# A change to a kernel

A Trainium2 kernel in Tile for eight cores. Each change is traced through the code before it is run; then its result is given, and at the end why.

## The inputs

From the reference program:

~~~python
D_MODEL = 1024
BATCH = 1
SEQ = 1024
DEPTH = 1
PLE_DIM = 256
MIX_WIDTH = D_MODEL
POOL_WIDTH = MIX_WIDTH // 2
POOL_WINDOWS = (2, 4, 8, 16)
N_POOL_GROUPS = len(POOL_WINDOWS)
POOL_GROUP = POOL_WIDTH // N_POOL_GROUPS
HEAD_DIM = 64
ATTN_WIDTH = MIX_WIDTH - POOL_WIDTH
N_Q_HEADS = ATTN_WIDTH // HEAD_DIM
N_KV_HEADS = 2
GQA_GROUP = N_Q_HEADS // N_KV_HEADS
KV_WIDTH = N_KV_HEADS * HEAD_DIM
IN_WIDTH = POOL_WIDTH + ATTN_WIDTH + 2 * KV_WIDTH
WINDOW = 128
BLOCK = 128
D_FF = 4 * D_MODEL
LN_EPS = 1e-5
DEEPNORM_ALPHA = (2 * DEPTH) ** 0.25
DEEPNORM_BETA = (8 * DEPTH) ** -0.25
NEG_INF = -1e30
kernel_name = "hymba_pool_swa_deepnorm_layer"
_drawn_inputs = setup_float32
def setup_float32(seed: int = 0) -> dict:
    key = jax.random.key(0)
    ks = jax.random.split(key, 16)
    f32 = jnp.float32
    def nrm(k, shape, std):
        return jax.random.normal(k, shape, f32) * std
    return {
        "x": nrm(ks[0], (BATCH, SEQ, D_MODEL), 1.0),
        "p": nrm(ks[1], (DEPTH, BATCH, SEQ, PLE_DIM), 1.0),
        "w_in": nrm(ks[2], (DEPTH, D_MODEL, IN_WIDTH), D_MODEL ** -0.5),
        "w_pool": nrm(ks[3], (DEPTH, N_POOL_GROUPS, POOL_GROUP, POOL_GROUP), POOL_GROUP ** -0.5),
        "pool_scale": 1.0 + nrm(ks[4], (DEPTH, POOL_WIDTH), 0.1),
        "attn_sinks": nrm(ks[5], (DEPTH, N_Q_HEADS), 0.5),
        "w_out": nrm(ks[6], (DEPTH, MIX_WIDTH, D_MODEL), MIX_WIDTH ** -0.5 * DEEPNORM_BETA),
        "ln1_g": 1.0 + nrm(ks[7], (DEPTH, D_MODEL), 0.05),
        "ln1_b": nrm(ks[8], (DEPTH, D_MODEL), 0.02),
        "w_ff1": nrm(ks[9], (DEPTH, D_MODEL, D_FF), D_MODEL ** -0.5),
        "w_ff2": nrm(ks[10], (DEPTH, D_FF, D_MODEL), D_FF ** -0.5 * DEEPNORM_BETA),
        "ln2_g": 1.0 + nrm(ks[11], (DEPTH, D_MODEL), 0.05),
        "ln2_b": nrm(ks[12], (DEPTH, D_MODEL), 0.02),
        "w_ple": nrm(ks[13], (DEPTH, PLE_DIM, D_MODEL), PLE_DIM ** -0.5),
        "w_ple_gate": nrm(ks[14], (DEPTH, D_MODEL, D_MODEL), D_MODEL ** -0.5),
        "b_ple_gate": nrm(ks[15], (DEPTH, D_MODEL), 0.02),
    }
def setup_float32(seed=0):
    import zlib
    import numpy as np
    out = dict(_drawn_inputs(seed))
    spreads = {}
    factors = {'attn_sinks': 8.0, 'ln1_b': 3.163, 'ln2_b': 3.22, 'b_ple_gate': 8.0}
    for name, (base, spread) in spreads.items():
        noise = np.random.default_rng([zlib.crc32(name.encode()), seed]).standard_normal(out[name].shape)
        drawn = base * np.exp(spread * noise) if base else spread * noise
        out[name] = __import__('jax').numpy.asarray(drawn.astype(out[name].dtype))
    for name, factor in factors.items():
        out[name] = (out[name] * factor).astype(out[name].dtype)
    return out
def setup_inputs():
    return {k: jnp.asarray(v).astype(jnp.bfloat16) for k, v in setup_float32(0).items()}
~~~

## The kernel

This version passes the check below. Lines that stand in the diff are not repeated here, as marked.

~~~python
import contextlib
import numpy as np
import concourse.bass as bass
from concourse import mybir
from concourse.libnrt import (
    PhysicalAddress,
    get_dma_mask_from_physical,
    logical_to_physical_core_id,
)
BF = mybir.dt.bfloat16
F32 = mybir.dt.float32
ALU = mybir.AluOpType
ACTF = mybir.ActivationFunctionType
AX = mybir.AxisListType
ENG = mybir.EngineType
ALPHA = 2.0 ** 0.25
EPS = 1e-5
WINDOWS = (2, 4, 8, 16)
BIG = 1.0e32
def input_shard_spec():
    return {
        "p": (None, None, ("core_a", "core_b", "hbm"), None),
        "w_ff1": (None, None, "hbm"),
        "w_ff2": (None, "hbm", None),
    }
def _tables():
    q = np.arange(128)[:, None]
    k = np.arange(256)[None, :]
# ... lines 29 to 42 stand in the diff
            t1[r, :, 256 + 128 * g : 384 + 128 * g] = own
            if r:
                dh = np.arange(128)[None, :] + 16 - np.arange(16)[:, None]
                t1[r, 0:16, 768 + 128 * g : 896 + 128 * g] = dh < w
    return t1, rec
def kernel(tc, ins, outs):
    import ml_dtypes
    nc = tc.nc
    out = outs[0]
    x = ins["x"][0]
    groups = [list(range(8))]
    t1, rec = _tables()
    t1_d = nc.inline_tensor(t1.astype(ml_dtypes.bfloat16), name="band_tab")
    rec_d = nc.inline_tensor(rec, name="rec_tab")
    id_d = nc.inline_tensor(np.eye(128).astype(ml_dtypes.bfloat16), name="ident_tab")
    with (
        tc.tile_pool(name="w", bufs=1) as wp,
        tc.tile_pool(name="a", bufs=1) as ap_,
        tc.tile_pool(name="ps", bufs=8, space=bass.MemoryType.PSUM) as pp,
# ... lines 62 to 73 stand in the diff
        wsrc = ins["w_in"][0].rearrange("(k p) n -> p k n", p=128)
# ... lines 75 to 115 stand in the diff
        w1 = []
        for i in range(4):
            t = wp.tile([128, 2, 2048], BF, name=f"w1_{i}")
            nc.sync.dma_start(t[:], w1s[:, 2 * i : 2 * i + 2, :])
            w1.append(t)
        wpl = wp.tile([128, 2, 1024], BF, name="wpl")
        nc.sync.dma_start(wpl[:], ins["w_ple"][0].rearrange("(k p) n -> p k n", p=128))
        w2s = ins["w_ff2"][0].rearrange("(k p) n -> p k n", p=128)
        w2 = []
        for i in range(4):
            t = wp.tile([128, 16, 256], BF, name=f"w2_{i}")
# ... lines 127 to 174 stand in the diff
            for a in range(2):
                j = 2 * jj + a
                for k in range(8):
                    nc.tensor.matmul(
                        bkq[:, a, :], wq[:, k, 128 * j : 128 * j + 128], xT[:, k, 128:256],
# ... lines 180 to 191 stand in the diff
        PT = [fb([128, 2, 2, 2, 128], BF, f"PT{jj}") for jj in range(2)]
        scs = []
        for j in range(4):
            sc = bank((128, 2, 256), F32, "sc")
            for g in range(2):
                nc.tensor.matmul(
                    sc[:, g, :], sid[:, 2 * j + g, :], dmt, start=(g == 0), stop=False, skip_group_check=True
# ... lines 199 to 242 stand in the diff
        for k in range(8):
            nc.tensor.matmul(bu[:], xT[:, k, 128:256], wu[:, k, :], start=(k == 0), stop=(k == 7))
# ... lines 245 to 252 stand in the diff
            nc.tensor.matmul(bd[:, g, :], ur[:, cs], tab[:, 256 + 128 * g : 384 + 128 * g], start=True, stop=False)
# ... lines 254 to 273 stand in the diff
            nc.vector.tensor_sub(A[:], st[:, 1, :], m2[:])
            nc.scalar.activation(A[:], A[:], ACTF.Ln, bias=epst[:])
            nc.scalar.activation(A[:], A[:], ACTF.Exp, scale=-0.5)
            for b in range(2):
                nc.vector.tensor_sub(
                    t[:, 4 * b : 4 * b + 4, :], rs[:, 4 * b : 4 * b + 4, 0, :], st[:, 0:1, :].broadcast_to([128, 4, n])
                )
            return A
        rs1 = sb([128, 8, 2, 128], BF, "rs1")
        for b in range(4):
            yo = bank((128, 2, 128), F32, "yo")
            for n in range(2):
                d = 2 * b + n
                for i in range(8):
                    src, w = (mixA, wo[1]) if i < 4 else (mixP, wo[0])
                    nc.tensor.matmul(
                        yo[:, n, :], w[:, i % 4, 128 * d : 128 * d + 128], src[:, i % 4, :],
                        start=(i == 0), stop=(i == 7),
                    )
            nc.vector.scalar_tensor_tensor(
                rs1[:, 2 * b : 2 * b + 2, 0, :], xT[:, 2 * b : 2 * b + 2, 128:256], ALPHA, yo[:],
# ... lines 295 to 305 stand in the diff
                h1[:, k, :], tb1[:, k, :], vT[:, k : k + 1], vT[:, 8 + k : 9 + k], op0=ALU.mult, op1=ALU.add
            )
# ... lines 308 to 314 stand in the diff
                    me = int(arm) % 128
                    peer = PhysicalAddress.from_phys(me ^ 1)
                    cc.remote_dma(
                        dst, src, remote_sem=sem, pid=peer.pnc, routing_id=peer.rid,
                        dma_engine_mask=get_dma_mask_from_physical(me, me ^ 1),
                    )
                cc.wait_inc(sem, 16, acquire=[dst])
            pair_send(hP[:], h1[:], cc.sems[0])
# ... lines 323 to 349 stand in the diff
                for d in range(4):
                    dd = 4 * c + d
                    for k in range(2):
                        nc.tensor.matmul(
                            bp[:, d, :], wpl[:, k, 128 * dd : 128 * dd + 128], pT[:, k, :],
                            start=(k == 0), stop=(k == 1),
# ... lines 356 to 430 stand in the diff
                    r = lg % 8
                    tgt = logical_to_physical_core_id(lg - r, arm.node_id_4, trn_type="TRN2")
                    if r:
                        dst = PhysicalAddress.from_phys(tgt)
                        assert dst.rid == arm.pa.rid
# ... lines 436 to 453 stand in the diff
~~~

## The check

Each version is built for the chip and then run in the instruction-level simulator with its race detector on. The run must end, and the outputs must be finite and agree with the reference within bounds. A version can fail by a data race, a semaphore race, a deadlock, NaN or inf, wrong values, a read of memory that it has not written, or a refusal by the build. The simulator fills memory that was never written with NaN and refuses most reads of bytes that still belong to an earlier tile. Tile gives a tile its slot at its first write; tiles of one tag take their slots in the order in which the code first writes them, while other ready work may be reordered; a deadlock over slots is found when the kernel is built.

## Change 1, to the kernel above

~~~diff
--- before.py
+++ after.py
@@ -29,14 +29,14 @@
     dist = (q + 128 - k).astype(np.float64)
     ok = (dist >= 0) & (dist < 128)
     t1 = np.zeros((8, 128, 1280), np.float64)
-    rec = np.zeros((8, 4, 128), np.float32)
+    rec = np.zeros((8, 64), np.float32)
     for r in range(8):
         pos = r * 128 - 128 + k
         t1[r, :, 0:256] = np.where(ok & (pos >= 0), dist, BIG)
         t = r * 128 + np.arange(128)
         for g, w in enumerate(WINDOWS):
             cnt = np.minimum(t + 1, w)
-            rec[r, g, :] = 1.0 / cnt
+            rec[r, 16 * g : 16 * g + 16] = 1.0 / cnt[:16]
             d = np.arange(128)[None, :] - np.arange(128)[:, None]
             own = ((d >= 0) & (d < w)).astype(np.float64)
             own[np.arange(128), np.arange(128)] -= cnt
@@ -62,12 +62,16 @@
         contextlib.ExitStack() as fstack,
     ):
         fp_ = fstack.enter_context(tc.tile_pool(name="f", bufs=1))
+        lp_ = fstack.enter_context(tc.tile_pool(name="l", bufs=1))
         def fb(shape, dt, name):
             return fp_.tile(shape, dt, name=name)
         def sb(shape, dt, name):
             return ap_.tile(shape, dt, name=name)
         def bank(shape=(128, 512), dt=F32, name="bk"):
             return pp.tile(list(shape), dt, name=name, tag="bk")
+        sched = fstack.enter_context(
+            tc.manual_schedule(engines={ENG.PE, ENG.Activation, ENG.DVE})
+        )
         nc.scalar.preload_act_table_set("natural_log_exp_and_others")
         ident = sb([128, 128], BF, "ident")
         nc.scalar.dma_start(ident[:], id_d[:, :])
@@ -75,41 +79,39 @@
         wkv = fb([128, 8, 256], BF, "wkv")
         nc.sync.dma_start(wkv[:], wsrc[:, :, 1024:1280])
         sp_pid = nc.sync.partition_id()
-        ac_pid = nc.scalar.partition_id()
         po_pid = nc.gpsimd.partition_id()
         xo = fb([128, 1024], BF, "xo")
         xh = fb([128, 1024], BF, "xh")
         nc.sync.dma_start(xo[:], x[bass.ds(sp_pid * 128, 128), :])
         nc.sync.dma_start(xh[:], x[bass.ds(((sp_pid + 7) % 8) * 128, 128), :])
-        tab = fb([128, 1280], BF, "tab")
-        nc.scalar.dma_start(tab[:], t1_d[bass.ds(ac_pid, 1), :, :].squeeze(0))
-        dmt = tab[:, 0:256]
         wq = fb([128, 8, 512], BF, "wq")
         nc.sync.dma_start(wq[:], wsrc[:, :, 512:1024])
+        tab = fb([128, 1280], BF, "tab")
+        nc.sync.dma_start(tab[:], t1_d[bass.ds(sp_pid, 1), :, :].squeeze(0))
+        dmt = tab[:, 0:256]
         wu = fb([128, 8, 512], BF, "wu")
         nc.sync.dma_start(wu[:], wsrc[:, :, 0:512])
         kTp = fb([128, 2, 2, 256], BF, "kTp")
         nc.gpsimd.memset(kTp[:], 0.0)
         sink16 = sb([128, 8], BF, "sink16")
         nc.gpsimd.dma_start(sink16[:], ins["attn_sinks"][0].partition_broadcast(128))
-        vrow = fb([44, 128], BF, "vrow")
-        for i, n in enumerate(["ln1_g", "ln1_b", "ln2_g", "ln2_b", "b_ple_gate"]):
+        vrow = fb([36, 128], BF, "vrow")
+        for i, n in enumerate(["ln1_g", "ln1_b", "ln2_g", "ln2_b"]):
             nc.gpsimd.dma_start(vrow[8 * i : 8 * i + 8, :], ins[n][0].rearrange("(k p) -> k p", p=128))
-        nc.gpsimd.dma_start(vrow[40:44, :], ins["pool_scale"][0].rearrange("(k p) -> k p", p=128))
-        rect = sb([128, 4, 128], F32, "rect")
+        nc.gpsimd.dma_start(vrow[32:36, :], ins["pool_scale"][0].rearrange("(k p) -> k p", p=128))
+        rec16 = fb([128, 4, 16], F32, "rec16")
         nc.gpsimd.dma_start(
-            rect[:].rearrange("p g t -> p (g t)"),
-            rec_d[bass.ds(po_pid, 1), :, :].rearrange("a g t -> (a g t)").partition_broadcast(128),
+            rec16[:].rearrange("p g t -> p (g t)"),
+            rec_d[bass.ds(po_pid, 1), :].squeeze(0).partition_broadcast(128),
         )
+        brow = sb([1, 1024], BF, "brow")
+        nc.gpsimd.dma_start(brow[:], ins["b_ple_gate"][:, :])
         prow = sb([128, 256], BF, "prow")
         nc.gpsimd.dma_start(prow[:], ins["p"][0, 0])
         wpool = wp.tile([128, 4, 128], BF, name="wpool")
         nc.sync.dma_start(wpool[:], ins["w_pool"][0].rearrange("g c d -> c g d"))
         wos = ins["w_out"][0]
-        wo = []
-        for i in range(2):
-            t = wp.tile([128, 4, 1024], BF, name=f"wo{i}")
-            wo.append(t)
+        wo = [wp.tile([128, 4, 1024], BF, name=f"wo{i}") for i in range(2)]
         for i in (1, 0):
             nc.sync.dma_start(wo[i][:], wos[512 * i : 512 * i + 512, :].rearrange("(k p) n -> p k n", p=128))
         w1s = ins["w_ff1"][0].rearrange("(k p) n -> p k n", p=128)
@@ -127,48 +129,65 @@
             nc.sync.dma_start(t[:], w2s[:, :, 256 * i : 256 * i + 256])
             w2.append(t)
         wg = wp.tile([128, 8, 1024], BF, name="wg")
-        wgs = ins["w_ple_gate"][0].rearrange("(k p) n -> p k n", p=128)
-        nc.sync.dma_start(wg[:], wgs)
-        sid = fb([128, 8, 128], BF, "sid")
-        for h in range(8):
-            nc.vector.tensor_scalar_mul(sid[:, h, :], ident[:], -(2.0 ** -(h + 1)))
+        nc.sync.dma_start(wg[:], ins["w_ple_gate"][0].rearrange("(k p) n -> p k n", p=128))
+        zz = sb([128, 512], BF, "zz")
+        nc.vector.memset(zz[:], 0.0)
+        def warm(n):
+            wk = bank(name="wk")
+            for _ in range(n):
+                nc.tensor.matmul(wk[:], zz[:, 0:128], zz[:], start=True, stop=True)
+        warm(9)
         ones = sb([128, 128], BF, "ones")
         nc.gpsimd.memset(ones[:], 1.0 / 1024.0)
         epst = sb([128, 1], F32, "epst")
         nc.gpsimd.memset(epst[:], EPS)
+        one1 = sb([1, 64], BF, "one1")
+        nc.gpsimd.memset(one1[:], 1.0)
+        rect = fb([128, 4, 128], F32, "rect")
+        for g in range(4):
+            nc.gpsimd.memset(rect[:, g, :], 1.0 / WINDOWS[g])
+        nc.gpsimd.tensor_copy(rect[:, :, 0:16], rec16[:])
         gat = sb([128, 7, 1024], BF, "gat")
         nc.gpsimd.memset(gat[:], 0.0)
+        wks = fb([128, 8, 128], BF, "wks")
+        nc.vector.tensor_copy(wks[:, :, 0:64], wkv[:, :, 64:128])
+        nc.vector.tensor_copy(wks[:, :, 64:128], wkv[:, :, 0:64])
+        sid = fb([128, 8, 128], BF, "sid")
+        for h in range(8):
+            nc.vector.tensor_scalar_mul(sid[:, h, :], ident[:], -(2.0 ** -(h + 1)))
         xT = sb([128, 8, 256], BF, "xT")
-        for half, src in ((1, xo), (0, xh)):
+        vt = fb([128, 2, 128], BF, "vt")
+        bkv = bank((128, 2, 128), F32, "bkv")
+        bkk = bank((128, 2, 256), F32, "bkk")
+        def xpose(half, src):
             tp = bank((128, 8, 128), BF, "tp")
             for k in range(8):
                 nc.tensor.transpose(tp[:, k, :], src[:, 128 * k : 128 * k + 128], ident[:])
             nc.vector.tensor_copy(xT[:, 0:4, 128 * half : 128 * half + 128], tp[:, 0:4, :])
             nc.scalar.activation(xT[:, 4:8, 128 * half : 128 * half + 128], tp[:, 4:8, :], ACTF.Copy)
-        wks = fb([128, 8, 128], BF, "wks")
-        nc.vector.tensor_copy(wks[:, :, 0:64], wkv[:, :, 64:128])
-        nc.vector.tensor_copy(wks[:, :, 64:128], wkv[:, :, 0:64])
-        bkk = bank((128, 2, 256), F32, "bkk")
-        for k in range(8):
-            nc.tensor.matmul(bkk[:, 0, :], wkv[:, k, 0:128], xT[:, k, :], start=(k == 0), stop=(k == 7))
-        for k in range(8):
-            nc.tensor.matmul(bkk[:, 1, :], wks[:, k, :], xT[:, k, :], start=(k == 0), stop=(k == 7))
-        nc.vector.tensor_copy(kTp[0:64, :, 0, :], bkk[0:64, :, :])
-        nc.scalar.activation(kTp[64:128, 1, 1, :], bkk[64:128, 0, :], ACTF.Copy)
-        nc.scalar.activation(kTp[64:128, 0, 1, :], bkk[64:128, 1, :], ACTF.Copy)
-        vt = fb([128, 2, 128], BF, "vt")
-        bkv = bank((128, 2, 128), F32, "bkv")
-        for h in range(2):
+        def vproj(h):
             for k in range(8):
                 nc.tensor.matmul(
                     bkv[:, h, :], xT[:, k, 128 * h : 128 * h + 128], wkv[:, k, 128:256],
                     start=(k == 0), stop=(k == 7),
                 )
+        xpose(1, xo)
+        xpose(0, xh)
+        vproj(1)
+        for a in range(2):
+            for k in range(8):
+                nc.tensor.matmul(
+                    bkk[:, a, :], wks[:, k, :] if a else wkv[:, k, 0:128], xT[:, k, :], start=(k == 0), stop=(k == 7)
+                )
+        vproj(0)
+        nc.vector.tensor_copy(kTp[0:64, :, 0, :], bkk[0:64, :, :])
+        nc.scalar.activation(kTp[64:128, 1, 1, :], bkk[64:128, 0, :], ACTF.Copy)
+        nc.scalar.activation(kTp[64:128, 0, 1, :], bkk[64:128, 1, :], ACTF.Copy)
         nc.vector.tensor_copy(vt[:], bkv[:])
-        vT = sb([128, 44], F32, "vT")
-        tpv = bank((128, 44), BF, "tpv")
-        nc.tensor.transpose(tpv[:], vrow[:], ident[0:44, 0:44])
-        nc.vector.tensor_copy(vT[:], tpv[:])
+        sk = sb([128, 4, 2], F32, "sk")
+        nc.vector.tensor_copy(sk[:], sink16[:].rearrange("p (j g) -> p j g", g=2))
+        nsk = sb([128, 4, 2], F32, "nsk")
+        nc.vector.tensor_scalar_mul(nsk[:], sk[:], -1.0)
         qT = fb([128, 4, 128], BF, "qT")
         for jj in range(2):
             bkq = bank((128, 2, 128), F32, "bkq")
@@ -180,12 +199,8 @@
                         start=(k == 0), stop=(k == 7),
                     )
             nc.scalar.activation(qT[:, 2 * jj : 2 * jj + 2, :], bkq[:], ACTF.Copy, scale=0.125)
-        sk = sb([128, 4, 2], F32, "sk")
-        nc.vector.tensor_copy(sk[:], sink16[:].rearrange("p (j g) -> p j g", g=2))
-        nsk = sb([128, 4, 2], F32, "nsk")
-        nc.vector.tensor_scalar_mul(nsk[:], sk[:], -1.0)
         nm = sb([128, 4, 2], F32, "nm")
-        P = fb([128, 4, 2, 256], BF, "P")
+        P = [fb([128, 2, 2, 256], BF, f"P{jj}") for jj in range(2)]
         den = sb([128, 4, 2], F32, "den")
         snk = sb([128, 4, 2], F32, "snk")
         rinv = sb([128, 4, 2], F32, "rinv")
@@ -199,44 +214,6 @@
                 )
             nc.tensor.matmul(sc[:], qT[:, j, :], kTp[:, j // 2], start=False, stop=True, skip_group_check=True)
             scs.append(sc)
-        for jj in range(2):
-            js = slice(2 * jj, 2 * jj + 2)
-            for j in (2 * jj, 2 * jj + 1):
-                nc.vector.tensor_reduce(nm[:, j, :], scs[j][:], axis=AX.X, op=ALU.max, negate=True)
-            nc.vector.tensor_tensor(nm[:, js, :], nm[:, js, :], nsk[:, js, :], op=ALU.min)
-            nc.vector.tensor_add(snk[:, js, :], sk[:, js, :], nm[:, js, :])
-            for j in (2 * jj, 2 * jj + 1):
-                for g in range(2):
-                    nc.scalar.activation(
-                        P[:, j, g, :], scs[j][:, g, :], ACTF.Exp, bias=nm[:, j, g : g + 1],
-                        accum_out=den[:, j, g : g + 1],
-                    )
-            nc.scalar.activation(snk[:, js, :], snk[:, js, :], ACTF.Exp)
-            nc.vector.tensor_add(den[:, js, :], den[:, js, :], snk[:, js, :])
-            nc.vector.reciprocal(rinv[:, js, :], den[:, js, :])
-            for j in (2 * jj, 2 * jj + 1):
-                for g in range(2):
-                    nc.vector.tensor_scalar_mul(P[:, j, g, :], P[:, j, g, :], rinv[:, j, g : g + 1])
-            tp = bank((128, 2, 2, 2, 128), BF, "tpP")
-            for h in range(2):
-                for g in range(2):
-                    for a in range(2):
-                        nc.tensor.transpose(
-                            tp[:, h, g, a, :], P[:, 2 * jj + a, g, 128 * h : 128 * h + 128], ident[:]
-                        )
-            nc.vector.tensor_copy(PT[jj][:, 0], tp[:, 0])
-            nc.scalar.activation(PT[jj][:, 1], tp[:, 1], ACTF.Copy)
-        mixA = sb([128, 4, 128], BF, "mixA")
-        mixP = sb([128, 4, 128], BF, "mixP")
-        for jj in range(2):
-            av = bank((128, 2, 128), F32, "av")
-            for g in range(2):
-                sl = slice(64 * g, 64 * g + 64)
-                for h in range(2):
-                    nc.tensor.matmul(
-                        av[sl], vt[:, h, 64 * jj : 64 * jj + 64], PT[jj][:, h, g], start=(h == 0), stop=(h == 1),
-                    )
-            nc.scalar.activation(mixA[:, 2 * jj : 2 * jj + 2, :], av[:], ACTF.Copy)
         ur = fb([128, 512], BF, "ur")
         uh = fb([16, 512], BF, "uh")
         bu = bank((128, 512), F32, "bu")
@@ -245,8 +222,53 @@
         buh = bank((16, 512), F32, "buh")
         for k in range(8):
             nc.tensor.matmul(buh[:], xT[:, k, 112:128], wu[:, k, :], start=(k == 0), stop=(k == 7))
+        def smax_a(jj):
+            js = slice(2 * jj, 2 * jj + 2)
+            for j in (2 * jj, 2 * jj + 1):
+                nc.vector.tensor_reduce(nm[:, j, :], scs[j][:], axis=AX.X, op=ALU.max, negate=True)
+            nc.vector.tensor_tensor(nm[:, js, :], nm[:, js, :], nsk[:, js, :], op=ALU.min)
+            nc.vector.tensor_add(snk[:, js, :], sk[:, js, :], nm[:, js, :])
+            for a in range(2):
+                j = 2 * jj + a
+                for g in range(2):
+                    nc.scalar.activation(
+                        P[jj][:, a, g, :], scs[j][:, g, :], ACTF.Exp, bias=nm[:, j, g : g + 1],
+                        accum_out=den[:, j, g : g + 1],
+                    )
+            nc.scalar.activation(snk[:, js, :], snk[:, js, :], ACTF.Exp)
+        def smax_b(jj):
+            js = slice(2 * jj, 2 * jj + 2)
+            nc.vector.tensor_add(den[:, js, :], den[:, js, :], snk[:, js, :])
+            nc.vector.reciprocal(rinv[:, js, :], den[:, js, :])
+            for a in range(2):
+                j = 2 * jj + a
+                for g in range(2):
+                    nc.vector.tensor_scalar_mul(P[jj][:, a, g, :], P[jj][:, a, g, :], rinv[:, j, g : g + 1])
+        def ptrans(jj):
+            tp = bank((128, 2, 2, 2, 128), BF, "tpP")
+            for h in range(2):
+                for g in range(2):
+                    for a in range(2):
+                        nc.tensor.transpose(tp[:, h, g, a, :], P[jj][:, a, g, 128 * h : 128 * h + 128], ident[:])
+            nc.vector.tensor_copy(PT[jj][:, 0], tp[:, 0])
+            nc.scalar.activation(PT[jj][:, 1], tp[:, 1], ACTF.Copy)
+        mixA = sb([128, 4, 128], BF, "mixA")
+        mixP = sb([128, 4, 128], BF, "mixP")
+        def attv(jj):
+            av = bank((128, 2, 128), F32, "av")
+            for g in range(2):
+                sl = slice(64 * g, 64 * g + 64)
+                for h in range(2):
+                    nc.tensor.matmul(
+                        av[sl], vt[:, h, 64 * jj : 64 * jj + 64], PT[jj][:, h, g], start=(h == 0), stop=(h == 1),
+                    )
+            nc.scalar.activation(mixA[:, 2 * jj : 2 * jj + 2, :], av[:], ACTF.Copy)
+        smax_a(0)
+        smax_a(1)
+        smax_b(0)
         nc.vector.tensor_copy(ur[:], bu[:])
         nc.scalar.activation(uh[:], buh[:], ACTF.Copy)
+        ptrans(0)
         bd = bank((128, 4, 128), F32, "bd")
         for g in range(4):
             cs = slice(128 * g, 128 * g + 128)
@@ -254,20 +276,30 @@
             nc.tensor.matmul(
                 bd[:, g, :], uh[:, cs], tab[0:16, 768 + 128 * g : 896 + 128 * g], start=False, stop=True
             )
+        smax_b(1)
+        attv(0)
         dT = fb([128, 4, 128], BF, "dT")
         nc.vector.tensor_mul(dT[:], bd[:], rect[:])
+        ptrans(1)
+        vT = sb([128, 36], F32, "vT")
+        tpv = bank((128, 36), BF, "tpv")
+        nc.tensor.transpose(tpv[:], vrow[:], ident[0:36, 0:36])
+        nc.vector.tensor_copy(vT[:], tpv[:])
         yp = bank((128, 4, 128), F32, "yp")
         for g in range(4):
             nc.tensor.matmul(yp[:, g, :], wpool[:, g, :], dT[:, g, :], start=True, stop=True)
+        attv(1)
         for g in range(4):
             if g % 2:
-                nc.scalar.activation(mixP[:, g, :], yp[:, g, :], ACTF.Copy, scale=vT[:, 40 + g : 41 + g])
+                nc.scalar.activation(mixP[:, g, :], yp[:, g, :], ACTF.Copy, scale=vT[:, 32 + g : 33 + g])
             else:
-                nc.vector.tensor_scalar_mul(mixP[:, g, :], yp[:, g, :], vT[:, 40 + g : 41 + g])
-        def ln_norm(rs, n, tag, t):
+                nc.vector.tensor_scalar_mul(mixP[:, g, :], yp[:, g, :], vT[:, 32 + g : 33 + g])
+        def ln_stats(rs, n, tag):
             st = bank((128, 2, n), F32, "st")
             for k in range(8):
                 nc.tensor.matmul(st[:], ones[:], rs[:, k], start=(k == 0), stop=(k == 7))
+            return st
+        def ln_rstd(st, n, tag, rs, t):
             m2 = sb([128, n], F32, "m2" + tag)
             A = sb([128, n], F32, "A" + tag)
             nc.scalar.activation(m2[:], st[:, 0, :], ACTF.Square)
@@ -295,11 +327,11 @@
                 op0=ALU.mult, op1=ALU.add,
             )
             nc.scalar.activation(rs1[:, 2 * b : 2 * b + 2, 1, :], rs1[:, 2 * b : 2 * b + 2, 0, :], ACTF.Square)
-        fstack.close()
-        lp_ = fstack.enter_context(tc.tile_pool(name="l", bufs=1, reuse_waits="tile"))
         h1 = sb([128, 8, 128], BF, "h1")
         tb1 = sb([128, 8, 128], BF, "tb1")
-        A1 = ln_norm(rs1, 128, "1", tb1)
+        st1 = ln_stats(rs1, 128, "1")
+        warm(7)
+        A1 = ln_rstd(st1, 128, "1", rs1, tb1)
         for k in range(8):
             nc.vector.tensor_mul(tb1[:, k, :], tb1[:, k, :], A1[:])
             nc.vector.tensor_scalar(
@@ -308,7 +340,7 @@
         hP = sb([128, 8, 128], BF, "hP")
         prc = [sb([128, 8, 64], BF, f"prc{i}") for i in range(2)]
         with tc.collective(
-            replica_groups=groups, shared_outs=[hP[:], prc[0][:], prc[1][:], gat[:]], sems=5
+            replica_groups=groups, shared_outs=[hP[:], prc[0][:], prc[1][:], gat[:]], sems=7
         ) as cc:
             def pair_send(dst, src, sem):
                 for arm in tc.SwitchCoreId([ENG.Pool], n=128):
@@ -323,27 +355,35 @@
             def ff1(src, HT, nm_):
                 r = lp_.tile([128, 16, 128], BF, name="rl" + nm_)
                 bks = [bank((128, 4, 128), F32, "f1") for _ in range(4)]
-                order = [(k, f) for k in range(8) for f in range(16)]
-                if nm_ == "p":
-                    order.sort(key=lambda kf: (kf[1] // 4, kf[0], kf[1]))
-                for k, f in order:
+                def mm(k, f):
                     nc.tensor.matmul(
                         bks[f // 4][:, f % 4, :], w1[k // 2][:, k % 2, 128 * f : 128 * f + 128], src[:, k, :],
                         start=(k == 0 and f % 4 == 0), stop=(k == 7), skip_group_check=True,
                     )
-                for b in range(4):
-                    nc.scalar.activation(r[:, 4 * b : 4 * b + 4, :], bks[b][:], ACTF.Relu)
-                    nc.vector.tensor_mul(
-                        HT[:, 4 * b : 4 * b + 4, :], r[:, 4 * b : 4 * b + 4, :], r[:, 4 * b : 4 * b + 4, :]
-                    )
+                def evac(b):
+                    s = slice(4 * b, 4 * b + 4)
+                    nc.scalar.activation(r[:, s, :], bks[b][:], ACTF.Relu)
+                    nc.vector.tensor_mul(HT[:, s, :], r[:, s, :], r[:, s, :])
+                if nm_ == "o":
+                    for k in range(8):
+                        for f in range(16):
+                            mm(k, f)
+                    for b in range(4):
+                        evac(b)
+                else:
+                    for b in range(4):
+                        for f in range(4 * b, 4 * b + 4):
+                            for k in range(8):
+                                mm(k, f)
+                        evac(b)
             Ho = lp_.tile([128, 16, 128], BF, name="Ho")
             Hp = lp_.tile([128, 16, 128], BF, name="Hp")
-            ff1(h1, Ho, "o")
             pT = lp_.tile([128, 2, 128], BF, name="pT")
             tpp = bank((128, 2, 128), BF, "tpp")
             for k in range(2):
                 nc.tensor.transpose(tpp[:, k, :], prow[:, 128 * k : 128 * k + 128], ident[:])
             nc.vector.tensor_copy(pT[:], tpp[:])
+            ff1(h1, Ho, "o")
             ple = lp_.tile([128, 8, 128], BF, name="ple")
             for c in range(2):
                 bp = bank((128, 4, 128), F32, "bp")
@@ -356,75 +396,79 @@
                         )
                 nc.scalar.activation(ple[:, 4 * c : 4 * c + 4, :], bp[:], ACTF.Copy)
             ff1(hP, Hp, "p")
-            def ff2(HT, X, first=False):
-                bks = [bank((128, 4, 64), F32, "f2") for _ in range(2)]
-                order = [(d, k) for d in range(8) for k in range(16)]
-                if first:
-                    order.sort(key=lambda dk: (dk[0] // 4, dk[1] // 12, dk[0], dk[1]))
+            def ff2_banks():
+                return [bank((128, 4, 64), F32, "f2") for _ in range(2)]
+            def ff2(bks, HT, X, ds, split=16):
+                order = sorted(((d, k) for d in ds for k in range(16)), key=lambda dk: (dk[1] // split, dk))
                 for d, k in order:
                     nc.tensor.matmul(
                         bks[d // 4][:, d % 4, :], w2[d // 2][:, k, 128 * (d % 2) : 128 * (d % 2) + 128],
                         HT[:, k, 64 * X : 64 * X + 64],
                         start=(k == 0 and d % 4 == 0), stop=(k == 15), skip_group_check=True,
                     )
-                return bks
             part = [sb([128, 8, 64], BF, f"part{i}") for i in range(2)]
             res = sb([128, 1024], BF, "res")
             res2 = [lp_.tile([128, 8, 64], F32, name=f"res2{i}") for i in range(2)]
-            def send_part(X):
-                bks = ff2(Hp, X, first=(X == 0))
-                nc.vector.tensor_copy(part[X][:, 0:4, :], bks[0][:])
-                nc.scalar.activation(part[X][:, 4:8, :], bks[1][:], ACTF.Copy)
+            rs2 = [lp_.tile([128, 8, 2, 64], BF, name=f"rs2{i}") for i in range(2)]
+            tb2 = [lp_.tile([128, 8, 64], BF, name=f"tb2{i}") for i in range(2)]
+            h2 = [lp_.tile([128, 8, 64], BF, name=f"h2{i}") for i in range(2)]
+            sg = [lp_.tile([128, 8, 64], BF, name=f"sg{i}") for i in range(2)]
+            def send(X):
                 pair_send(prc[X][:], part[X][:], cc.sems[1 + X])
+            def resid(X):
                 nc.vector.scalar_tensor_tensor(
                     res2[X][:], h1[:, :, 64 * X : 64 * X + 64], ALPHA, prc[X][:], op0=ALU.mult, op1=ALU.add
                 )
-            rs2 = [lp_.tile([128, 8, 2, 64], BF, name=f"rs2{i}") for i in range(2)]
-            def own(X):
-                bks = ff2(Ho, X)
+            def own(X, bks, b):
+                s = slice(2 * b, 2 * b + 2)
+                nc.vector.tensor_add(
+                    rs2[X][:, s, 0, :], res2[X][:, s, :], bks[b // 2][:, 2 * (b % 2) : 2 * (b % 2) + 2, :]
+                )
+                nc.scalar.activation(rs2[X][:, s, 1, :], rs2[X][:, s, 0, :], ACTF.Square)
+            def normed(X, A):
                 for b in range(4):
                     s = slice(2 * b, 2 * b + 2)
-                    nc.vector.tensor_add(
-                        rs2[X][:, s, 0, :], res2[X][:, s, :], bks[b // 2][:, 2 * (b % 2) : 2 * (b % 2) + 2, :]
-                    )
-                    nc.scalar.activation(rs2[X][:, s, 1, :], rs2[X][:, s, 0, :], ACTF.Square)
-            def tail(X):
-                xs = slice(64 * X, 64 * X + 64)
-                tb = lp_.tile([128, 8, 64], BF, name=f"tb{X}")
-                h2 = lp_.tile([128, 8, 64], BF, name=f"h2{X}")
-                A = ln_norm(rs2[X], 64, f"2{X}", tb)
-                for b in range(4):
-                    s = slice(2 * b, 2 * b + 2)
-                    nc.vector.tensor_mul(tb[:, s, :], tb[:, s, :], A[:].unsqueeze(1).broadcast_to([128, 2, 64]))
+                    nc.vector.tensor_mul(
+                        tb2[X][:, s, :], tb2[X][:, s, :], A[:].unsqueeze(1).broadcast_to([128, 2, 64])
+                    )
                     for k in (2 * b, 2 * b + 1):
                         nc.vector.tensor_scalar(
-                            h2[:, k, :], tb[:, k, :], vT[:, 16 + k : 17 + k], vT[:, 24 + k : 25 + k],
+                            h2[X][:, k, :], tb2[X][:, k, :], vT[:, 16 + k : 17 + k], vT[:, 24 + k : 25 + k],
                             op0=ALU.mult, op1=ALU.add,
                         )
+            def gate(X):
                 bg = [bank((128, 4, 64), F32, "bg") for _ in range(2)]
+                for d in range(8):
+                    nc.tensor.matmul(
+                        bg[d // 4][:, d % 4, :], brow[:, 128 * d : 128 * d + 128], one1[:],
+                        start=(d % 4 == 0), stop=False, skip_group_check=True,
+                    )
                 for k in range(8):
                     for d in range(8):
                         nc.tensor.matmul(
-                            bg[d // 4][:, d % 4, :], wg[:, k, 128 * d : 128 * d + 128], h2[:, k, :],
-                            start=(k == 0 and d % 4 == 0), stop=(k == 7), skip_group_check=True,
+                            bg[d // 4][:, d % 4, :], wg[:, k, 128 * d : 128 * d + 128], h2[X][:, k, :],
+                            start=False, stop=(k == 7), skip_group_check=True,
                         )
-                sg = lp_.tile([128, 8, 64], BF, name=f"sg{X}")
-                ro = bank((128, 1024), BF, "ro")
-                for c in range(2):
-                    s = slice(4 * c, 4 * c + 4)
-                    for d in range(4 * c, 4 * c + 4):
-                        nc.scalar.activation(
-                            sg[:, d, :], bg[c][:, d % 4, :], ACTF.Sigmoid, bias=vT[:, 32 + d : 33 + d]
-                        )
-                    nc.vector.tensor_mul(sg[:, s, :], sg[:, s, :], ple[:, s, xs])
-                    nc.vector.tensor_add(sg[:, s, :], sg[:, s, :], h2[:, s, :])
-                    for d in range(4 * c, 4 * c + 4):
-                        nc.tensor.transpose(ro[xs, 128 * d : 128 * d + 128], sg[:, d, :], ident[:])
-                    cs = slice(512 * c, 512 * c + 512)
-                    if c:
-                        nc.scalar.activation(res[xs, cs], ro[xs, cs], ACTF.Copy)
-                    else:
-                        nc.vector.tensor_copy(res[xs, cs], ro[xs, cs])
+                return bg
+            def sigm(X, bg, c):
+                s = slice(4 * c, 4 * c + 4)
+                nc.scalar.activation(sg[X][:, s, :], bg[c][:], ACTF.Sigmoid)
+                nc.vector.tensor_mul(sg[X][:, s, :], sg[X][:, s, :], ple[:, s, 64 * X : 64 * X + 64])
+                nc.vector.tensor_add(sg[X][:, s, :], sg[X][:, s, :], h2[X][:, s, :])
+            def rows(X, c, eng):
+                xs = slice(64 * X, 64 * X + 64)
+                ro = bank((128, 512), BF, "ro")
+                for d in range(4):
+                    nc.tensor.transpose(ro[xs, 128 * d : 128 * d + 128], sg[X][:, 4 * c + d, :], ident[:])
+                cs = slice(512 * c, 512 * c + 512)
+                if eng:
+                    nc.scalar.activation(res[xs, cs], ro[xs], ACTF.Copy)
+                else:
+                    nc.vector.tensor_copy(res[xs, cs], ro[xs])
+            def gather(X, c):
+                xs = slice(64 * X, 64 * X + 64)
+                cs = slice(512 * c, 512 * c + 512)
+                sem = cc.sems[3 + 2 * X + c]
                 for arm in tc.SwitchCoreId([ENG.Pool], n=256):
                     me = int(arm) % 128
                     lg = arm.logical
@@ -436,18 +480,64 @@
                         mask = get_dma_mask_from_physical(me, tgt)
                         eng = [e for e in range(16) if mask >> e & 1][:8]
                         cc.remote_dma(
-                            gat[xs, r - 1, :], res[xs, :], remote_sem=cc.sems[3 + X], pid=dst.pnc,
+                            gat[xs, r - 1, cs], res[xs, cs], remote_sem=sem, pid=dst.pnc,
                             routing_id=dst.rid, dma_engine_mask=sum(1 << e for e in eng),
                         )
                     else:
-                        cc.wait_inc(cc.sems[3 + X], 56, acquire=[gat[xs]])
-                nc.sync.dma_start(out[0, 64 * X : 64 * X + 64, :], res[xs, :])
-                nc.sync.dma_start(
-                    out[0, 128:1024, :].rearrange("(r p) n -> p r n", p=128)[xs], gat[xs]
-                )
-            send_part(0)
-            own(0)
-            send_part(1)
-            tail(0)
-            own(1)
-            tail(1)
+                        cc.wait_inc(sem, 56, acquire=[gat[xs, :, cs]])
+            def store(X, c):
+                xs = slice(64 * X, 64 * X + 64)
+                cs = slice(512 * c, 512 * c + 512)
+                nc.sync.dma_start(out[0, 64 * X : 64 * X + 64, cs], res[xs, cs])
+                nc.sync.dma_start(out[0, 128:1024, :].rearrange("(r p) n -> p r n", p=128)[xs, :, cs], gat[xs, :, cs])
+            b0 = ff2_banks()
+            ff2(b0, Hp, 0, range(0, 4), split=12)
+            nc.vector.tensor_copy(part[0][:, 0:4, :], b0[0][:])
+            ff2(b0, Hp, 0, range(4, 8))
+            nc.scalar.activation(part[0][:, 4:8, :], b0[1][:], ACTF.Copy)
+            send(0)
+            b1 = ff2_banks()
+            ff2(b1, Ho, 0, range(8))
+            resid(0)
+            for b in range(4):
+                own(0, b1, b)
+            b2 = ff2_banks()
+            ff2(b2, Hp, 1, range(0, 4))
+            stA = ln_stats(rs2[0], 64, "20")
+            nc.vector.tensor_copy(part[1][:, 0:4, :], b2[0][:])
+            ff2(b2, Hp, 1, range(4, 8))
+            AA = ln_rstd(stA, 64, "20", rs2[0], tb2[0])
+            nc.scalar.activation(part[1][:, 4:8, :], b2[1][:], ACTF.Copy)
+            send(1)
+            nc.scalar.preload_act_table_set("sigmoid_and_others")
+            normed(0, AA)
+            b3 = ff2_banks()
+            ff2(b3, Ho, 1, range(0, 4))
+            bgA = gate(0)
+            resid(1)
+            own(1, b3, 0)
+            own(1, b3, 1)
+            ff2(b3, Ho, 1, range(4, 6))
+            sigm(0, bgA, 0)
+            sigm(0, bgA, 1)
+            nc.scalar.preload_act_table_set("natural_log_exp_and_others")
+            own(1, b3, 2)
+            for c in range(2):
+                rows(0, c, 0)
+            ff2(b3, Ho, 1, range(6, 8))
+            for c in range(2):
+                gather(0, c)
+            for c in range(2):
+                store(0, c)
+            own(1, b3, 3)
+            stB = ln_stats(rs2[1], 64, "21")
+            AB = ln_rstd(stB, 64, "21", rs2[1], tb2[1])
+            nc.scalar.preload_act_table_set("sigmoid_and_others")
+            normed(1, AB)
+            bgB = gate(1)
+            for c in range(2):
+                sigm(1, bgB, c)
+                rows(1, c, c)
+                gather(1, c)
+            for c in range(2):
+                store(1, c)
~~~

### Trace

**Step 1. Hunks in order.**
- `_tables`: `rec` shrinks to `(8, 64)`, first 16 tokens per window.
- Pools: `lp_` ("l") opens in `fstack` right after "f". `manual_schedule` covers PE, Activation and DVE.
- Loads: `tab` moves to the sync queue. `vrow` becomes 36 rows. `rec16` and `brow` are new. `rect` moves to pool "f".
- Warm-up: `zz` is new and `warm(n)` takes a "bk" bank. `one1` is new. `sid` and `wks` move.
- Projections become `xpose` and `vproj`. `tpv` and `vT` move later.
- Softmax becomes `smax_a`, `smax_b`, `ptrans` and `attv`. `P` becomes two tiles.
- `ln_norm` splits into `ln_stats` and `ln_rstd`.
- `fstack.close()` and the later opening of "l" with `reuse_waits="tile"` are removed.
- Collective: `sems=7`. `ff1`, `ff2`, `own`, `gate`, `rows`, `gather` and `store` are rearranged.

**Step 2. Table.** For g = 3, `rec[r, 48:64]` takes `1.0 / cnt[:16]`. For r = 0, cnt is 1..16; for r = 7 it is 16 throughout. From t = 16 on, `cnt` equals w, which `memset(rect[:, g, :], 1.0 / WINDOWS[g])` supplies. `rec_d[bass.ds(po_pid, 1), :].squeeze(0)` has 64 elements, matching `rec16` at 4×16. `gpsimd.tensor_copy(rect[:, :, 0:16], rec16[:])` touches SBUF only, and Tile orders it after the memsets and the DMA. The values hold.

**Step 3. Do pools "f" and "l" still fit now that they are live together?** Before, `fstack.close()` freed "f" and "l" opened afterwards. Now both open at the top and nothing closes them before the `with` ends. Each name is its own tag with bufs=1. Bytes per partition, small tiles padded to 32:

- "w": `wpool` 1024, `wo` 16384, `w1` 32768, `wpl` 4096, `w2` 32768, `wg` 16384. Sum 103424.
- "a": `ident` 256, `sink16` 32, `brow` 2048 (one partition used, bytes reserved on all), `prow` 512, `zz` 1024, `ones` 256, `epst` 32, `one1` 128, `gat` 14336, `xT` 4096, six small softmax tiles 192, `mixA` and `mixP` 2048, `vT` 160, `m2`/`A` for three calls 2048, `rs1` 4096, `h1`, `tb1`, `hP` 6144, `prc` 2048, `part` 2048, `res` 2048. Sum 43552.
- "f": `wkv` 4096, `xo` and `xh` 4096, `wq` 8192, `tab` 2560, `wu` 8192, `kTp` 2048, `vrow` 256, `rec16` 256, `rect` 2048, `wks` 2048, `sid` 2048, `vt` 512, `qT` 1024, `P0` and `P1` 4096, `PT` 4096, `ur` 1024, `uh` 1024, `dT` 1024. Sum 48640.
- "l": `rlo` and `rlp` 8192, `Ho` and `Hp` 8192, `pT` 512, `ple` 2048, `res2` 4096, `rs2` 4096, `tb2` 2048, `h2` 2048, `sg` 2048. Sum 33280.

Total: 103424 + 43552 + 48640 + 33280 = 228896 bytes.

The Trainium skill's SBUF page gives 224 KiB active per partition less 16 KiB of descriptor scratch, about 208 KiB or 212992 bytes. The total exceeds that by 15904 bytes. It is below the raw 229376, so the refusal depends on the scratch being reserved. This kernel issues DMAs from GpSimd, whose descriptor rings occupy that carveout.

**Step 4. Does the same count allow the passing version?** Its "a" has `rect` 2048 but no `brow`, `zz` or `one1`, and `vT` pads to 192: 42400. Its "f" lacks `rect` and `rec16`: 46336. With "w", 192192 bytes; "l" at 33280 came after the close, in place of the larger "f". That fits in 212992, so the count agrees with the passing code, and the overlap between "f" and "l" was what made room.

**Step 5. Could slots of "f" serve "l"?** Tags share slots only within one pool, and the names are all different. A slot assigned at first write is still a slot of its own pool's region. No printed line merges the two regions, so Step 3 stands.

**Step 6. PSUM banks under the fixed order: is there a cycle?** Eight "bk" slots. After the projections the open tiles are four `sc`, `bu` and `buh`, six in all; `tpP` makes seven and `bd` eight. The next is `av`. By then DVE and Activation have `smax_a(0)` and `smax_a(1)` ahead, reading `scs[0..3]`, whose writers precede in PE order, so those slots return. At the end, `b3` (2), `bgA` (2) and two `ro` make six. `b3` stays open while `own(1, b3, 0)` reads bank 0 and `ff2(b3, Ho, 1, range(4, 6))` writes bank 1. No cycle appears.

**Step 7. Accumulation flags.** `vproj(1)` finishes before `vproj(0)` starts in the same bank. The latter's start clears written-bits, not data, as the PSUM page of the Trainium skill says, so half 1 survives. In `gate`, `start=(d % 4 == 0)` clears the bank once; d = 1..3 overwrite clear columns, then the `k` matmuls add. In `b3`, d = 6 and 7 arrive after `own(1, b3, 2)` has read d = 4 and 5; their columns still have clear bits. K is 1 in `brow[:, 128 * d : 128 * d + 128]` against `one1[:]`, bf16 on partition 0 for both. The sums are right.

**Step 8. Semaphores.** `cc.sems[3 + 2 * X + c]` spans 3..6, and `sems=7` covers it. Each gets seven senders with eight engines: 7 × 8 = 56, equal to the wait. `sems[0..2]` serve pair sends. No semaphore is shared by two gathers.

**Step 9. Remaining indices.** `vrow` has 4 × 8 + 4 = 36 rows, and `vT[:, 32 + g : 33 + g]` reads the scale rows; the gate bias no longer uses them. `ro` is (128, 512) bf16, 1024 bytes, within a bank, and `ro[xs]` reads only the 64 partitions transposed. `gat` columns `cs` are acquired before `store` reads them.

**Step 10. Weighing.** Dataflow, flags, semaphores and bank order close. The one failure is space: 228896 bytes of simultaneously live pools against about 212992 usable, met while building on every schedule, before anything runs. The doubt left is whether the scratch is withheld in this build. The forecast is a refusal for lack of SBUF.

Verdict before the run: the build refuses it (chance of passing: 15 in 100).

### Result

The version was refused by the build.

~~~text
ValueError: Not enough space for pool "l" with 32.5 kb per partition, max_allocated=0 in MemoryType.SB. There was 16.8125 kb per partition left
Pool allocated at kernel.py:78
~~~

## Trying a fix

Step 3 found this fault. Pool "l" asks 32.5 kb, its 33280 bytes; 16.8125 kb is left, 160 bytes below its estimate, so 15.6875 kb is missing. Opening "l" beside live "f" set it off. Moving `rlo`, `rlp`, `Ho` and `Hp` into dead "f" slots supplies 16 kb and leaves `sched` open.

~~~diff
--- before.py
+++ after.py
@@ -65,5 +65,5 @@
         lp_ = fstack.enter_context(tc.tile_pool(name="l", bufs=1))
         def fb(shape, dt, name):
-            return fp_.tile(shape, dt, name=name)
+            return fp_.tile(shape, dt, name=name, tag=name)
         def sb(shape, dt, name):
             return ap_.tile(shape, dt, name=name)
@@ -354,5 +354,5 @@
             pair_send(hP[:], h1[:], cc.sems[0])
             def ff1(src, HT, nm_):
-                r = lp_.tile([128, 16, 128], BF, name="rl" + nm_)
+                r = fp_.tile([128, 16, 128], BF, name="rl" + nm_, tag="wkv")
                 bks = [bank((128, 4, 128), F32, "f1") for _ in range(4)]
                 def mm(k, f):
@@ -377,6 +377,6 @@
                                 mm(k, f)
                         evac(b)
-            Ho = lp_.tile([128, 16, 128], BF, name="Ho")
-            Hp = lp_.tile([128, 16, 128], BF, name="Hp")
+            Ho = fp_.tile([128, 16, 128], BF, name="Ho", tag="wq")
+            Hp = fp_.tile([128, 16, 128], BF, name="Hp", tag="wu")
             pT = lp_.tile([128, 2, 128], BF, name="pT")
             tpp = bank((128, 2, 128), BF, "tpp")
~~~

Pool "l" falls to 16.5 kb against 16.8125 kb left, and "f" does not grow, since `wkv`, `wq` and `wu` hold at least 4096 bytes. The last readers of all three precede the new first writes on the fixed engine orders, and `rlp` follows the last read of `rlo`, so the slot waits should form no cycle. The margin is only 0.3125 kb, and a fault after allocation may have been hidden. Chance of passing: 80 in 100.

The patched version passed the check.

The run confirms that the slots of "f" hold the four tiles and that no deadlock or race follows; it was not on a chip. The patch cures the fault for the check. It gives up the overlap between `rlo` and `rlp`, which share the slot of `wkv`, and "f" stays open to the end. Another place is closing "f" before "l" opens, with `manual_schedule` kept outside `fstack`. The hunk with `tag=name` was not tested alone.

## Why change 1 failed

The deciding rule comes from the message together with the SBUF page of the Trainium skill: pools live at the same time must fit together in what remains after the descriptor scratch. Before the change, `fstack.close()` protected these lines, since it returned "f" before "l" opened.

On a chip. The build refuses this version, so no program exists and nothing reaches a chip.

The trace in hindsight. The forecast was right. Step 3 decided it by adding the four pools, and Step 4 confirmed it by showing that the passing version fits only because "f" closes first.

The result settles Step 10's doubt, "whether the scratch is withheld in this build": the space left puts the limit at about 212832 bytes by the counted tiles, far below the raw 229376. The 160 bytes between that and 212992 are not explained by the printed lines.

Step 5 holds: "f" and "l" do not share space while both are open. The patch shares space by placing tiles of "l" under tags of "f", within one pool. The refusal left Steps 6 to 9 untested; the patched version passed with the bank order, flags, semaphores and indices that they describe.

To carry over. When a change moves a pool's opening, deletes the close of another pool or adds or enlarges tiles, add up in bytes all pools live at the same time and compare with the 224 KiB less the 16 KiB scratch, not with the raw size.
